# Two-layer token trunk with gated attention branches, causal convolution and normalization

A Trainium2 kernel in Tile, and a series of changes to it. Each change is traced through the code, then its result is given.

The kernel runs two layers over 256 tokens of width 1024, held as two 128-partition tiles `xs`, and ends with a final norm. In each layer `norm` scales the tokens, TensorE transposes them into `hTh` and `hTl` as high and low parts, and weight tiles streamed by the sync queue through the six `raw` slots are, all but the `w1` tiles, split the same way into `hi` and `lo`. The products feed two attention parts and a convolution, which are gated into `sg`, split into `mixh` and `mixl`, and multiplied by the output weights before being added to `xs`. ScalarE does activations and copies, VectorE and GpSimd do the elementwise work. Tracked dependencies between tile accesses order the engines and the DMAs, and a tile that needs an occupied slot of its tag waits until every access to the previous holder is done.

## The inputs

The reference program's inputs, by name, type and shape:

~~~text
x: float32 [1, 256, 1024]
norm_g: float32 [2, 1024]
w_in: float32 [2, 1024, 3612]
fox_b: float32 [2, 4]
conv_w: float32 [2, 31, 256]
conv_b: float32 [2, 256]
conv_ln_g: float32 [2, 256]
conv_ln_b: float32 [2, 256]
conv_pw: float32 [2, 256, 256]
cmp_pe_k: float32 [2, 32, 64]
cmp_pe_v: float32 [2, 32, 64]
cmp_k_w1: float32 [2, 2048, 256]
cmp_k_w2: float32 [2, 256, 64]
cmp_v_w1: float32 [2, 2048, 256]
cmp_v_w2: float32 [2, 256, 64]
w_out: float32 [2, 1024, 1024]
final_g: float32 [1024]
~~~

## The kernel

This version passes the check below.

~~~python
import math
from contextlib import ExitStack
import numpy as np
import concourse.bass as bass
import concourse.tile as tile
from concourse import mybir
from concourse._compat import with_exitstack
F32 = mybir.dt.float32
F32R = mybir.dt.float32r
AF = mybir.ActivationFunctionType
ALU = mybir.AluOpType
AX = mybir.AxisListType
PS = bass.MemoryType.PSUM
L, T, DM = 2, 256, 1024
RAW, HILO = 6, 8
LO_A, LO_B = "VVV", "VVV"
LO_S = "PPPPPPPPPPPPVVVVPPPPPPPP"
LO_O = "PPPPPPPP"
EPS = 1e-6
NEG = -1e30
GELU_C = math.sqrt(2.0 / math.pi)
FQ, FK, FV, FF, FG, GLU, CG = 0, 256, 512, 768, 772, 1028, 1540
NQ, NKC, NVC, NKS, NVS, NKW, NVW, NGL, NGT = 1796, 2308, 2436, 2564, 2692, 2820, 2948, 3076, 3100
HEAD_PERM = np.concatenate(
    [np.r_[j * 64:(j + 1) * 64, (4 + j) * 64:(5 + j) * 64] for j in range(4)])
def _r(a, n):
    return np.arange(a, a + n)
S_COLS = np.concatenate([
    _r(NKC, 128), _r(NVC, 128),
    _r(GLU, 128), _r(GLU + 256, 128), _r(GLU + 128, 128), _r(GLU + 384, 128),
    _r(NKW, 128), _r(NKS, 128),
    NQ + HEAD_PERM,
    _r(FQ, 256), _r(FK, 256),
    _r(FG, 256), _r(CG, 256), NGT + HEAD_PERM])
NS = len(S_COLS) // 128
A_COLS = np.concatenate([_r(NVS, 128), _r(NVW, 128), _r(NGL, 24)])
B_COLS = np.concatenate([_r(FV, 256), _r(FF, 4)])
NA, NB = len(A_COLS), len(B_COLS)
O_ROWS = np.concatenate([_r(0, 512), 512 + HEAD_PERM])
SM = {}
_o = 0
for _n, _w in (("cw", 62), ("cb", 2), ("lg", 2), ("lb", 2), ("pek", 32), ("pev", 32), ("fb", 4)):
    SM[_n] = (_o, _w)
    _o += _w
SM_N = _o
W2 = {"w2k": (0, 128), "w2v": (128, 128), "pw": (256, 512)}
W2_N = 768
CF = {}
_o = 0
for _n, _w in (("id", 128), ("tri", 512), ("cq", 256), ("sq", 256), ("ck", 256), ("sk", 256),
               ("cc", 16), ("sc", 16), ("s4", 32), ("vm", 8), ("val", 2), ("fx", 6), ("mk", 384), ("cm", 32)):
    CF[_n] = (_o, _w)
    _o += _w
CF_N = _o
def _consts():
    c = np.zeros((128, CF_N), np.float32)
    def put(n, a):
        o, w = CF[n]
        c[:, o:o + w] = a
    p = np.arange(128)
    put("id", np.eye(128))
    tri = np.zeros((128, 2, 256))
    for t in range(2):
        tri[:, t, :] = (p[:, None] + 128 * t) <= np.arange(256)[None, :]
    put("tri", tri.reshape(128, 512))
    inv = (np.float32(500000.0) ** (-np.arange(0, 16, 2, dtype=np.float32) / np.float32(16))).astype(np.float32)
    d = p % 64
    def tables(pos):
        ang = pos.astype(np.float32)[None, :] * inv[d % 8][:, None]
        rot = (d < 16)[:, None]
        cos = np.where(rot, np.cos(ang.astype(np.float64)), 1.0)
        sin = np.where(rot, np.sin(ang.astype(np.float64)), 0.0) * np.where(d < 8, -1.0, 1.0)[:, None]
        return cos.astype(np.float32), sin.astype(np.float32)
    cos, sin = tables(np.arange(256))
    put("cq", cos * np.float32(0.125))
    put("sq", sin * np.float32(0.125))
    put("ck", cos)
    put("sk", sin)
    cos, sin = tables(np.arange(16) * 16 + 31)
    put("cc", cos * np.float32(0.5))
    put("sc", sin * np.float32(0.5))
    put("s4", np.tile(np.eye(32), (4, 1)))
    vm = np.zeros((128, 4, 2))
    for g in range(2):
        for j in range(4):
            vm[g * 64 + j * 16:g * 64 + j * 16 + 16, j, g] = 0.5
    put("vm", vm.reshape(128, 8))
    put("val", np.stack([p >= 31, np.ones(128)], 1))
    i = p % 32
    put("fx", np.stack([i == 0, i == 1, (i == 2) | (i == 3), (i == 0) | (i == 1),
                        -1.0 * (i == 2), -1.0 * (i == 3)], 1))
    q = p[:, None]
    diag = np.where(q >= p[None, :], 0.0, NEG)
    put("mk", np.concatenate([diag, np.zeros((128, 128)), diag], 1))
    n = np.arange(16)[None, :]
    put("cm", np.concatenate([np.where((16 * n + 31 <= q + 128 * t) & (n < 15), 0.0, NEG) for t in range(2)], 1))
    return c
SWAP8 = list(range(8, 16)) + list(range(0, 8)) + list(range(16, 32))
@with_exitstack
def trunk(ctx, tc, a, out, dbg=None):
    nc = tc.nc
    ve, sc, gp, te = nc.vector, nc.scalar, nc.gpsimd, nc.tensor
    cp = ctx.enter_context(tc.tile_pool(name="cp", bufs=1))
    wp = ctx.enter_context(tc.tile_pool(name="wp", bufs=1))
    pp = ctx.enter_context(tc.tile_pool(name="pp", bufs=1, space=PS))
    xs = [cp.tile([128, DM], F32, name=f"x{t}", tag="x", bufs=2) for t in range(2)]
    def load_x(t):
        nc.sync.dma_start(xs[t], a["x"][t * 128:(t + 1) * 128])
    load_x(0)
    gB = []
    def load_g(src, nm):
        g = cp.tile([128, DM], F32, name=nm, tag="gB", bufs=1)
        nc.sync.dma_start(g, bass.AP(tensor=src.tensor, offset=src.offset, ap=[[0, 128], [1, DM]]))
        gB.append(g)
    cf = cp.tile([128, CF_N], F32, name="cf")
    nc.sync.dma_start(cf[:, 0:128], a["cf"][:, 0:128])
    def C(n, i=None):
        o, w = CF[n]
        return cf[:, o:o + w] if i is None else cf[:, o + i:o + i + 1]
    load_g(a["norm_g"][0], "g0")
    def raw(src, n, nm):
        w = wp.tile([128, 1024], F32, name=nm, tag="raw", bufs=RAW)
        nc.sync.dma_start(w[:, :n], src)
        return w[:, :n]
    def split(w, n, nm, eng):
        hi = wp.tile([128, 1024], F32R, name=nm + "h", tag="hi", bufs=HILO)[:, :n]
        lo = wp.tile([128, 1024], F32R, name=nm + "l", tag="lo", bufs=HILO)[:, :n]
        sc.copy(hi, w)
        eng = gp if eng == "P" else ve
        eng.tensor_tensor(lo, w, hi.bitcast(F32), op=ALU.subtract)
        return hi, lo
    def psum(tag, bufs, nm):
        return pp.tile([128, 512], F32, name=nm, tag=tag, bufs=bufs)
    def pz(nm):
        return psum("z", 2, nm)
    def pscore(nm):
        return psum("s", 3, nm)
    def ppt(nm):
        return psum("pt", 2, nm)
    def po(nm):
        return psum("o", 1, nm)
    ypad = cp.tile([128, 2, 286], F32, name="ypad")
    gp.memset(ypad[:, :, 0:30], 0.0)
    hTh = cp.tile([128, 8, 256], F32R, name="hTh")
    hTl = cp.tile([128, 8, 256], F32R, name="hTl")
    mixh, mixl = hTh, hTl
    mhalf = cp.tile([128, 2], F32, name="mhalf")
    gp.memset(mhalf, -0.5)
    def rsqrt(dst, src, n):
        ve.tensor_scalar(dst, src, EPS, None, op0=ALU.add)
        gp.tensor_tensor(dst, dst, mhalf[:, :n], op=ALU.pow)
    def flip(n):
        return (ve.tensor_copy, sc.copy)[n % 2]
    for l in range(L):
        def nm(s):
            return f"{s}_{l}"
        ms = cp.tile([128, 4], F32, name=nm("ms"), tag="ms", bufs=2)
        rs = cp.tile([128, 2], F32, name=nm("rs"), tag="rs", bufs=2)
        sm = cp.tile([128, SM_N], F32, name=nm("sm"), tag="sm", bufs=2)
        w2 = cp.tile([128, W2_N], F32, name=nm("w2"), tag="w2", bufs=1)
        def S(n):
            if n in W2:
                o, w = W2[n]
                return w2[:, o:o + w]
            o, w = SM[n]
            return sm[:, o:o + w]
        KS = ((0, 3), (3, 3), (6, 2))
        wA = [raw(a["wA"][l, :, k * NA:(k + n) * NA], n * NA, nm(f"wA{k}")) for k, n in KS]
        if l == 0:
            load_x(1)
        wB = [raw(a["wB"][l, :, k * NB:(k + n) * NB], n * NB, nm(f"wB{k}")) for k, n in KS]
        nc.sync.dma_start(sm, a["sm"][l])
        if l == 0:
            nc.sync.dma_start(cf[:, 128:], a["cf"][:, 128:])
        def norm(t, src, g):
            h = cp.tile([128, DM], F32, name=nm(f"h{t}"), tag="P", bufs=4)
            sc.activation(h[:, 0:512], src[:, 0:512], AF.Square, scale=1.0 / 32.0, accum_out=ms[:, 2 * t:2 * t + 1])
            ve.scalar_tensor_tensor(h[:, 512:], src[:, 512:], 1.0 / 1024.0, src[:, 512:], op0=ALU.mult,
                                    op1=ALU.mult, accum_out=ms[:, 2 * t + 1:2 * t + 2])
            r = rs[:, t:t + 1]
            ve.tensor_scalar(r, ms[:, 2 * t:2 * t + 1], ms[:, 2 * t + 1:2 * t + 2], EPS, op0=ALU.add, op1=ALU.add)
            gp.tensor_tensor(r, r, mhalf[:, 0:1], op=ALU.pow)
            for c in (slice(0, 512), slice(512, 1024)):
                ve.scalar_tensor_tensor(h[:, c], src[:, c], r, g[:, c], op0=ALU.mult, op1=ALU.mult)
            return h
        for t in range(2):
            h = norm(t, xs[t], gB[l])
            for k4 in range(2):
                p = ppt(nm(f"hp{t}{k4}"))
                for i in range(4):
                    k = k4 * 4 + i
                    te.transpose(p[:, i * 128:(i + 1) * 128], h[:, k * 128:(k + 1) * 128], C("id"))
                pv = p.rearrange("p (k c) -> p k c", k=4)
                dst = hTh[:, k4 * 4:k4 * 4 + 4, t * 128:(t + 1) * 128]
                sc.copy(dst, pv)
                ve.tensor_tensor(hTl[:, k4 * 4:k4 * 4 + 4, t * 128:(t + 1) * 128], pv,
                                 dst.bitcast(F32), op=ALU.subtract)
        wA = [split(w, n * NA, nm(f"wA{k}"), LO_A[i]) for i, (w, (k, n)) in enumerate(zip(wA, KS))]
        wB = [split(w, n * NB, nm(f"wB{k}"), LO_B[i]) for i, (w, (k, n)) in enumerate(zip(wB, KS))]
        vsw = cp.tile([128, 2, 256], F32, name=nm("vsw"), tag="vsw", bufs=1)
        fv = cp.tile([128, 2, 256], F32, name=nm("fv"), tag="fv", bufs=1)
        gl = cp.tile([128, 2, 24], F32, name=nm("gl"), tag="gl", bufs=1)
        ff = cp.tile([128, 2, 4], F32, name=nm("ff"), tag="ff", bufs=1)
        def mprod(t, w, n, name):
            p = pz(name)
            tok = slice(t * 128, (t + 1) * 128)
            for k in range(8):
                hi, lo = (x[:, (k % 3) * n:(k % 3 + 1) * n] for x in w[k // 3])
                te.matmul(p[:, :n], hTh[:, k, tok], hi, start=k == 0, stop=False)
                te.matmul(p[:, :n], hTh[:, k, tok], lo, start=False, stop=False)
                te.matmul(p[:, :n], hTl[:, k, tok], hi, start=False, stop=k == 7)
            return p
        for t in range(2):
            p = mprod(t, wA, NA, nm(f"pA{t}"))
            sc.copy(vsw[:, t, :], p[:, :256])
            sc.activation(gl[:, t, :], p[:, 256:280], AF.Tanh, scale=0.5)
            p = mprod(t, wB, NB, nm(f"pB{t}"))
            ve.tensor_copy(fv[:, t, :], p[:, :256])
            ve.tensor_tensor(ff[:, t, :], p[:, 256:260], S("fb"), op=ALU.add)
        gate = cp.tile([128, 2, 8, 3], F32, name=nm("gate"), tag="gate", bufs=1)
        for t in range(2):
            ve.tensor_scalar(gate[:, t].rearrange("p h b -> p (h b)"), gl[:, t, :], 1.0, 0.5,
                             op0=ALU.add, op1=ALU.mult)
            ve.tensor_scalar(gate[:, t, :, 0], gate[:, t, :, 0], C("val", t), None, op0=ALU.mult)
        ffv = ff.rearrange("p t h -> p (t h)")
        fa = cp.tile([128, 8], F32, name=nm("fa"), tag="fa", bufs=1)
        fe = cp.tile([128, 8], F32, name=nm("fe"), tag="fe", bufs=1)
        ls = cp.tile([128, 8], F32, name=nm("ls"), tag="ls", bufs=1)
        lsr = cp.tile([128, 512], F32, name=nm("lsr"), tag="ru", bufs=2)
        lsr = lsr[:, 0:256].rearrange("p (t h i) -> p t h i", t=2, h=4)
        ve.scalar_tensor_tensor(fa, ffv, -1.0, ffv, op0=ALU.mult, op1=ALU.max)
        sc.activation(fe, fa, AF.Exp, scale=-1.0)
        sc.activation(fe, fe, AF.Ln, bias=1.0)
        ve.scalar_tensor_tensor(ls, ffv, 0.0, fe, op0=ALU.min, op1=ALU.subtract)
        ve.tensor_copy(lsr.rearrange("p t h i -> p (t h) i"), ls.unsqueeze(2).broadcast_to([128, 8, 32]))
        pc = ppt(nm("pc"))
        for t in range(2):
            te.matmul(pc[:, :256], lsr[:, t].rearrange("p h i -> p (h i)"),
                      C("tri")[:, t * 256:(t + 1) * 256], start=t == 0, stop=t == 1)
        cc = cp.tile([128, 512], F32, name=nm("cc"), tag="rr", bufs=2)
        ch, cl = cc[:, 0:256].bitcast(F32R), cc[:, 256:512]
        cL = cp.tile([128, 256], F32R, name=nm("cL"), tag="cL", bufs=1)
        cR = cp.tile([128, 256], F32R, name=nm("cR"), tag="cR", bufs=1)
        ct = cp.tile([128, 512], F32, name=nm("ct"), tag="ru", bufs=2)
        ct, ct2 = ct[:, 0:256], ct[:, 256:512]
        sc.copy(ch, pc[:, :256])
        ve.tensor_tensor(cl, pc[:, :256], ch.bitcast(F32), op=ALU.subtract)
        ve.tensor_scalar(ct, ch.bitcast(F32), C("fx", 0), C("fx", 2), op0=ALU.mult, op1=ALU.add)
        ve.scalar_tensor_tensor(cL, cl, C("fx", 1), ct, op0=ALU.mult, op1=ALU.add)
        ve.tensor_scalar(ct2, ch.bitcast(F32), C("fx", 4), C("fx", 3), op0=ALU.mult, op1=ALU.add)
        ve.scalar_tensor_tensor(cR, cl, C("fx", 5), ct2, op0=ALU.mult, op1=ALU.add)
        def sprod2(i0):
            p = pz(nm(f"ps{i0}"))
            for i in range(2):
                w = raw(a["wS"][l, i0 + i], 1024, nm(f"wS{i0 + i}"))
                hi, lo = split(w, 1024, nm(f"wS{i0 + i}"), LO_S[i0 + i])
                hi = hi.rearrange("p (k c) -> p k c", k=8)
                lo = lo.rearrange("p (k c) -> p k c", k=8)
                o = p[:, i * 256:(i + 1) * 256]
                for k in range(8):
                    te.matmul(o, hi[:, k], hTh[:, k], start=k == 0, stop=False)
                    te.matmul(o, hi[:, k], hTl[:, k], start=False, stop=False)
                    te.matmul(o, lo[:, k], hTh[:, k], start=False, stop=k == 7)
            return p.rearrange("p (i t) -> p i t", i=2)
        def split_qk(hi, lo, x):
            sc.copy(hi, x)
            ve.tensor_tensor(lo, x, hi.bitcast(F32), op=ALU.subtract)
        def qk(o, qh, ql, kh, kl, start, stop=True):
            te.matmul(o, qh, kh, start=start, stop=False)
            te.matmul(o, qh, kl, start=False, stop=False)
            te.matmul(o, ql, kh, start=False, stop=stop)
        def rope(src, cos, sin, shape, name):
            r = cp.tile([128, 512], F32, name=nm(name + "r"), tag="rr", bufs=2)
            u = cp.tile([128, 512], F32, name=nm(name + "u"), tag="ru", bufs=2)
            n = int(np.prod(shape))
            if len(shape) == 2:
                rv = r[:, :n].rearrange("p (i t) -> p i t", i=shape[0])
                uv = u[:, :n].rearrange("p (i t) -> p i t", i=shape[0])
            else:
                rv, uv = r[:, :n], u[:, :n]
            ve.stream_shuffle(rv, src, SWAP8)
            ve.tensor_tensor(uv, src, cos, op=ALU.mult)
            ve.tensor_tensor(rv, rv, sin, op=ALU.mult)
            ve.tensor_tensor(uv, uv, rv, op=ALU.add)
            return uv
        def masked(o, x, m, mx):
            ve.tensor_tensor_reduce(o, x, m, -1.0, 3.0e38, ALU.add, ALU.min, mx)
        sg = cp.tile([128, 8, 256], F32, name=nm("sg"), tag="sg", bufs=1)
        def gate_tiles(i):
            p = sprod2(16 + 2 * i)
            u = cp.tile([128, 2, 256], F32, name=nm(f"tg{i}"), tag="tg", bufs=2)
            sc.activation(u, p, AF.Tanh, scale=0.5)
            ve.scalar_tensor_tensor(sg[:, 2 * i:2 * i + 2], u, 1.0, p, op0=ALU.add, op1=ALU.mult)
        def mixed(c0, n, src, scale, cols=slice(0, 256)):
            m = sg[:, c0:c0 + n, cols]
            ve.scalar_tensor_tensor(m, m, scale, src, op0=ALU.mult, op1=ALU.mult)
        def mix_split(c0, n, cols=slice(0, 256)):
            m = sg[:, c0:c0 + n, cols]
            h = mixh[:, c0:c0 + n, cols]
            sc.copy(h, m)
            ve.tensor_tensor(mixl[:, c0:c0 + n, cols], m, h.bitcast(F32), op=ALU.subtract)
        def conv_out():
            pt = po(nm("lnp"))
            st = cp.tile([128, 2, 6], F32, name=nm("st"), tag="st", bufs=1)
            mv = cp.tile([128, 2, 2], F32, name=nm("mv"), tag="mv", bufs=1)
            rv = cp.tile([128, 2], F32, name=nm("rv"), tag="rv", bufs=1)
            yn = cp.tile([128, 2, 256], F32, name=nm("yn"), tag="rr", bufs=2)
            for t in range(2):
                for c in (1, 0):
                    o = t * 256 + c * 128
                    te.transpose(pt[:, o:o + 128], yc[:, c, t * 128:(t + 1) * 128], C("id"))
                ve.bn_stats(st[:, t], pt[:, t * 256:(t + 1) * 256])
                ve.bn_aggr(mv[:, t], st[:, t])
            rsqrt(rv, mv[:, :, 1], 2)
            yield
            pn = ppt(nm("lnq"))
            for t in range(2):
                ve.tensor_scalar(yn[:, t], pt[:, t * 256:(t + 1) * 256], mv[:, t, 0:1], rv[:, t:t + 1],
                                 op0=ALU.subtract, op1=ALU.mult)
                for c in range(2):
                    te.transpose(pn[:, c * 256 + t * 128:c * 256 + t * 128 + 128], yn[:, t, c * 128:(c + 1) * 128],
                                 C("id"))
            yl = cp.tile([128, 2, 256], F32, name=nm("yl"), tag="rr", bufs=2)
            yt = cp.tile([128, 2, 256], F32, name=nm("yt"), tag="ru", bufs=2)
            for c in range(2):
                sc.activation(yl[:, c], pn[:, c * 256:(c + 1) * 256], AF.Identity, bias=S("lb")[:, c:c + 1],
                              scale=S("lg")[:, c:c + 1])
            sc.activation(yt, yl, AF.Tanh, scale=0.5)
            ve.scalar_tensor_tensor(yt, yt, 1.0, yl, op0=ALU.add, op1=ALU.mult)
            yield
            pw = S("pw").rearrange("p (k c) -> p k c", k=2)
            pcv = ppt(nm("pcv"))
            for c in range(2):
                for k in range(2):
                    te.matmul(pcv[:, c * 256:(c + 1) * 256], pw[:, k, c * 128:(c + 1) * 128], yt[:, k],
                              start=k == 0, stop=k == 1)
            yield
            mixed(2, 2, pcv.rearrange("p (i t) -> p i t", i=2), 0.25)
        def glu(i):
            p = sprod2(2 + 2 * i)
            th = cp.tile([128, 512], F32, name=nm(f"th{i}"), tag="tg", bufs=2)[:, 0:256]
            sc.activation(th, p[:, 1], AF.Tanh, scale=0.5)
            ve.scalar_tensor_tensor(ypad[:, i, 30:], th, 1.0, p[:, 0], op0=ALU.add, op1=ALU.mult)
        cw = cp.tile([128, 62], F32, name=nm("cw"), tag="cw", bufs=1)
        gp.tensor_scalar(cw, S("cw"), 0.5, None, op0=ALU.mult)
        yc = cp.tile([128, 2, 256], F32, name=nm("yc"), tag="yc", bufs=1)
        def conv(c):
            y = yc[:, c]
            ve.tensor_scalar(y, ypad[:, c, 0:256], cw[:, c * 31:c * 31 + 1], S("cb")[:, c:c + 1],
                             op0=ALU.mult, op1=ALU.add)
            for k in range(1, 31):
                ve.scalar_tensor_tensor(y, ypad[:, c, k:k + 256], cw[:, c * 31 + k:c * 31 + k + 1], y,
                                        op0=ALU.mult, op1=ALU.add)
        glu(0)
        glu(1)
        fqh, fql, fkh, fkl = (t_[:, i] for t_ in (
            cp.tile([128, 2, 2, 256], F32R, name=nm(n), tag="P", bufs=4) for n in ("fq", "fk")) for i in range(2))
        p = sprod2(12)
        sc.mul(fqh, p, 0.125)
        ve.scalar_tensor_tensor(fql, p, 0.125, fqh.bitcast(F32), op0=ALU.mult, op1=ALU.subtract)
        p = sprod2(14)
        sc.copy(fkh, p)
        ve.tensor_tensor(fkl, p, fkh.bitcast(F32), op=ALU.subtract)
        gate_tiles(0)
        ofx = po(nm("ofx"))
        ofv = ofx.rearrange("p (i t) -> p i t", i=2)
        for i in range(2):
            pts = []
            P = cp.tile([128, 2, 384], F32, name=nm(f"fP{i}"), tag="P", bufs=4)
            mx = cp.tile([128, 4], F32, name=nm(f"fmx{i}"), tag="mx", bufs=4)
            su = cp.tile([128, 4], F32, name=nm(f"fsu{i}"), tag="su", bufs=4)
            for g in range(2):
                h = 2 * i + g
                s = pscore(nm(f"fs{h}"))
                r = slice(g * 64, (g + 1) * 64)
                rh = slice(32 * h, 32 * h + 32)
                for o, n, qs in ((0, 128, slice(0, 128)), (128, 256, slice(128, 256))):
                    qk(s[:, o:o + n], fqh[r, i, qs], fql[r, i, qs], fkh[r, i, 0:n], fkl[r, i, 0:n], o == 0, False)
                    te.matmul(s[:, o:o + n], cL[rh, qs], cR[rh, 0:n], start=False, stop=o > 0)
                for b, cs in ((0, slice(0, 128)), (1, slice(128, 384))):
                    c = 2 * g + b
                    masked(P[:, g, cs], s[:, cs], C("mk")[:, cs], mx[:, c:c + 1])
                    sc.activation(P[:, g, cs], P[:, g, cs], AF.Exp, bias=mx[:, c:c + 1], scale=-1.0,
                                  accum_out=su[:, c:c + 1])
            ve.reciprocal(su, su)
            for g in range(2):
                for b, cs in ((0, slice(0, 128)), (1, slice(128, 384))):
                    c = 2 * g + b
                    ve.tensor_scalar(P[:, g, cs], P[:, g, cs], su[:, c:c + 1], None, op0=ALU.mult)
                pt = ppt(nm(f"fpt{i}{g}"))
                for b in range(3):
                    te.transpose(pt[:, b * 128:(b + 1) * 128], P[:, g, b * 128:(b + 1) * 128], C("id"))
                PT = cp.tile([128, 512], F32, name=nm(f"fPT{i}{g}"), tag="PT", bufs=4)
                flip(g)(PT[:, :384], pt[:, :384])
                pts.append(PT)
            for g in range(2):
                vc = slice((2 * i + g) * 64, (2 * i + g) * 64 + 64)
                te.matmul(ofv[g * 64:(g + 1) * 64, i, :], fv[:, 0, vc], pts[g][:, 0:256], start=i == 0, stop=False)
            for g in range(2):
                vc = slice((2 * i + g) * 64, (2 * i + g) * 64 + 64)
                te.matmul(ofv[g * 64:(g + 1) * 64, i, 128:256], fv[:, 1, vc], pts[g][:, 256:384],
                          start=False, stop=i == 1)
        mixed(0, 2, ofv, 0.5)
        load_g(a["norm_g"][1] if l == 0 else a["final_g"], nm("gn"))
        pkv = sprod2(0)
        nc.sync.dma_start(w2, a["w2"][l])
        hT = ppt(nm("hidT"))
        xps = []
        for i in range(2):
            xp = cp.tile([128, 16, 2, 16], F32, name=nm(f"xp{i}"), tag="xp", bufs=2)
            gp.memset(xp[:, :, :, 15:16], 0.0)
            pe = S(("pek", "pev")[i]).rearrange("p (j b) -> p j b", j=2)
            for g in range(2):
                for l2 in range(2):
                    r = slice(g * 64, (g + 1) * 64)
                    v = pkv[r, i, l2:]
                    v = bass.AP(tensor=v.tensor, offset=v.offset, ap=[list(v.ap[0]), [2, 16], [16, 15]])
                    ve.tensor_tensor(xp[l2 * 64:(l2 + 1) * 64, :, g, 0:15], v,
                                     pe[r, l2, :].unsqueeze(2).broadcast_to([64, 16, 15]), op=ALU.add)
            xps.append(xp)
        def compress(i):
            xp = xps[i]
            w1 = [raw(a["w1"][l, i, q], 1024, nm(f"w1{i}{q}")).rearrange("p (k c) -> p k c", k=4) for q in range(4)]
            xp = xp.rearrange("p l g n -> p l (g n)")
            ph = ppt(nm(f"ph{i}"))
            for q in range(4):
                for j in range(4):
                    te.matmul(ph[j * 32:(j + 1) * 32, :256], xp[:, q * 4 + j, :], w1[q][:, j, :],
                              start=q == 0, stop=q == 3)
            part = cp.tile([128, 256], F32, name=nm(f"part{i}"), tag="ru", bufs=2)
            sc.copy(part, ph[:, :256])
            for m in range(2):
                te.matmul(hT[:, i * 64 + m * 32:i * 64 + m * 32 + 32], part[:, m * 128:(m + 1) * 128], C("s4"),
                          start=True, stop=True)
        kh = cp.tile([128, 528], F32R, name=nm("kh"), tag="kh", bufs=1)
        kl = cp.tile([128, 528], F32R, name=nm("kl"), tag="kl", bufs=1)
        p = sprod2(6)
        ckb = C("ck").unsqueeze(1).broadcast_to([128, 2, 256])
        skb = C("sk").unsqueeze(1).broadcast_to([128, 2, 256])
        cqb = C("cq").unsqueeze(1).broadcast_to([128, 2, 256])
        sqb = C("sq").unsqueeze(1).broadcast_to([128, 2, 256])
        al = slice(None)
        kr = rope(p, ckb, skb, (2, 256), "k")
        for c, src in ((slice(0, 128), kr[:, 0, 128:256]), (slice(128, 256), kr[:, 0, 0:128]),
                       (slice(272, 528), kr[:, 1])):
            split_qk(kh[:, c], kl[:, c], src)
        qh = cp.tile([128, 4, 256], F32R, name=nm("qh"), tag="qh", bufs=1)
        ql = cp.tile([128, 4, 256], F32R, name=nm("ql"), tag="ql", bufs=1)
        compress(0)
        for i in range(2):
            p = sprod2(8 + 2 * i)
            q = rope(p, cqb, sqb, (2, 256), f"q{i}")
            split_qk(qh[:, 2 * i:2 * i + 2], ql[:, 2 * i:2 * i + 2], q)
            if i == 0:
                compress(1)
        hid = cp.tile([128, 128], F32, name=nm("hid"), tag="hid", bufs=1)
        g1 = cp.tile([128, 128], F32, name=nm("g1"), tag="g1", bufs=1)
        g2 = cp.tile([128, 128], F32, name=nm("g2"), tag="g2", bufs=1)
        gk = cp.tile([128, 2, 32], F32, name=nm("gk"), tag="gk", bufs=1)
        gv = cp.tile([128, 4, 4, 16], F32, name=nm("gv"), tag="gv", bufs=1)
        ve.tensor_copy(hid, hT[:, :128])
        ve.tensor_tensor(g1, hid, hid, op=ALU.mult)
        ve.tensor_scalar(g1, g1, 0.044715, 1.0, op0=ALU.mult, op1=ALU.add)
        ve.tensor_tensor(g1, g1, hid, op=ALU.mult)
        sc.activation(g2, g1, AF.Tanh, scale=GELU_C)
        ve.scalar_tensor_tensor(gk.rearrange("p m c -> p (m c)"), g2[:, 0:64], 1.0, hid[:, 0:64],
                                op0=ALU.add, op1=ALU.mult)
        hv = hid[:, 64:128].rearrange("p (m n) -> p m n", n=16)
        tv = g2[:, 64:128].rearrange("p (m n) -> p m n", n=16)
        ve.scalar_tensor_tensor(tv, tv, 1.0, hv, op0=ALU.add, op1=ALU.mult)
        ve.tensor_copy(gv, tv.unsqueeze(2).broadcast_to([128, 4, 4, 16]))
        pk = ppt(nm("pkv"))
        w2k = S("w2k").rearrange("p (m d) -> p m d", m=2)
        w2v = S("w2v").rearrange("p (m d) -> p m d", m=2)
        for g in range(2):
            for m in range(2):
                te.matmul(pk[g * 64:(g + 1) * 64, 0:16], w2k[:, m], gk[:, m, g * 16:(g + 1) * 16],
                          start=m == 0, stop=m == 1)
        for m in range(2):
            te.matmul(pk[:, 16:80], gv[:, 2 * m:2 * m + 2].rearrange("p g j n -> p (g j n)"), w2v[:, m],
                      start=m == 0, stop=m == 1)
        vbd = cp.tile([128, 4, 2, 64], F32, name=nm("vbd"), tag="vbd", bufs=1)
        kc = rope(pk[:, 0:16], C("cc"), C("sc"), (16,), "kc")
        split_qk(kh[:, 256:272], kl[:, 256:272], kc)
        ve.tensor_tensor(vbd.rearrange("p j g d -> p (j g) d"),
                         pk[:, 16:80].unsqueeze(1).broadcast_to([128, 8, 64]),
                         C("vm").unsqueeze(2).broadcast_to([128, 8, 64]), op=ALU.mult)
        conv(0)
        conv(1)
        gate_tiles(1)
        steps = conv_out()
        next(steps)
        for t in range(2):
            ops = po(nm(f"on{t}"))
            opv = ops.rearrange("p (j c) -> p j c", j=4)
            qs = slice(t * 128, (t + 1) * 128)
            pcm = cp.tile([128, 2, 4, 16], F32, name=nm(f"pcm{t}"), tag="pcm", bufs=2)
            nk = 128 * (t + 1)
            for j in range(4):
                P = cp.tile([128, 2, 2, nk], F32, name=nm(f"P{t}{j}"), tag="P", bufs=4)
                mx = cp.tile([128, 4], F32, name=nm(f"mx{t}{j}"), tag="mx", bufs=4)
                su = cp.tile([128, 4], F32, name=nm(f"su{t}{j}"), tag="su", bufs=4)
                for g in range(2):
                    r = slice(g * 64, (g + 1) * 64)
                    qq = qh[r, j, qs], ql[r, j, qs]
                    s = pscore(nm(f"sw{t}{j}{g}"))
                    if t == 0:
                        qk(s[:, 0:272], *qq, kh[r, 128:400], kl[r, 128:400], True)
                        br = (s[:, 0:128], s[:, 144:272])
                        msk = (C("mk")[:, 0:128], C("mk")[:, 0:128])
                        cm = s[:, 128:144]
                    else:
                        qk(s[:, 0:272], *qq, kh[r, 0:272], kl[r, 0:272], True)
                        s2 = pscore(nm(f"ss{t}{j}{g}"))
                        qk(s2[:, 0:256], *qq, kh[r, 272:528], kl[r, 272:528], True)
                        br = (s[:, 0:256], s2[:, 0:256])
                        msk = (C("mk")[:, 0:256], C("mk")[:, 128:384])
                        cm = s[:, 256:272]
                    for b in range(2):
                        c = 2 * g + b
                        masked(P[:, g, b], br[b], msk[b], mx[:, c:c + 1])
                        sc.activation(P[:, g, b], P[:, g, b], AF.Exp, bias=mx[:, c:c + 1], scale=-1.0,
                                      accum_out=su[:, c:c + 1])
                    ve.tensor_copy(pcm[:, g, j], cm)
                co = cp.tile([128, 2, 2], F32, name=nm(f"co{t}{j}"), tag="co", bufs=4)
                ve.reciprocal(su, su)
                gt = gate[:, t].rearrange("p (g j) b -> p g j b", g=2)[:, :, j]
                ve.tensor_tensor(co[:, :, 0], su.rearrange("p (g b) -> p g b", g=2)[:, :, 0], gt[:, :, 2],
                                 op=ALU.mult)
                ve.tensor_tensor(co[:, :, 1], su.rearrange("p (g b) -> p g b", g=2)[:, :, 1], gt[:, :, 1],
                                 op=ALU.mult)
                PT = []
                for g in range(2):
                    for b in range(2):
                        ve.tensor_scalar(P[:, g, b], P[:, g, b], co[:, g, b:b + 1], None, op0=ALU.mult)
                nb = 2 * (t + 1)
                for g in range(2):
                    Pg = P[:, g].rearrange("p b c -> p (b c)")
                    if t == 1 or g == 0:
                        pt = ppt(nm(f"pt{t}{j}{g}"))
                    o0 = 0 if t == 1 else g * 256
                    for b in range(nb):
                        te.transpose(pt[:, o0 + b * 128:o0 + (b + 1) * 128], Pg[:, b * 128:(b + 1) * 128], C("id"))
                    if t == 1 or g == 0:
                        PTt = cp.tile([128, 512], F32, name=nm(f"PT{t}{j}{g}"), tag="PT", bufs=4)
                    if t == 1 or g == 1:
                        sc.copy(PTt, pt)
                    PT.append(PTt[:, o0:o0 + nb * 128])
                blk = ((0, 128), (0, 0)) if t == 0 else ((1, 128), (0, 128), (0, 0), (1, 0))
                for b, (kt, vo) in enumerate(blk):
                    for g in range(2):
                        te.matmul(opv[g * 64:(g + 1) * 64, j], vsw[:, kt, vo + g * 64:vo + g * 64 + 64],
                                  PT[g][:, b * 128:(b + 1) * 128], start=b == 0 and j == 0, stop=False)
                next(steps, None)
            cmx = cp.tile([128, 8], F32, name=nm(f"cmx{t}"), tag="cmx", bufs=2)
            csu = cp.tile([128, 8], F32, name=nm(f"csu{t}"), tag="csu", bufs=2)
            pf = pcm.rearrange("p g j n -> p (g j) n")
            ve.tensor_tensor(pf, pf, C("cm")[:, 16 * t:16 * t + 16].unsqueeze(1).broadcast_to([128, 8, 16]),
                             op=ALU.add)
            ve.tensor_reduce(cmx, pf, axis=AX.X, op=ALU.max)
            ve.tensor_tensor(pf, pf, cmx.unsqueeze(2).broadcast_to([128, 8, 16]), op=ALU.subtract)
            sc.activation(pf, pf, AF.Exp)
            ve.tensor_reduce(csu, pf, axis=AX.X, op=ALU.add)
            ve.reciprocal(csu, csu)
            ve.tensor_tensor(csu, csu, gate[:, t, :, 0], op=ALU.mult)
            ve.tensor_tensor(pf, pf, csu.unsqueeze(2).broadcast_to([128, 8, 16]), op=ALU.mult)
            pt = ppt(nm(f"ptc{t}"))
            te.transpose(pt[:, 0:128], pcm.rearrange("p g j n -> p (g j n)"), C("id"))
            PTc = cp.tile([128, 128], F32, name=nm(f"PTc{t}"), tag="PTc", bufs=1)
            sc.copy(PTc, pt[:, 0:128])
            for j in range(4):
                te.matmul(opv[:, j], vbd[:, j].rearrange("p g d -> p (g d)"), PTc, start=False, stop=j == 3)
            if t == 0:
                gate_tiles(2)
                gate_tiles(3)
            mixed(4, 4, opv, 0.5, qs)
            if t == 0:
                mix_split(0, 4)
            mix_split(4, 4, qs)
        w = []
        for n in range(2):
            for k2 in range(4):
                r = raw(a["wo"][l, n, k2], 1024, nm(f"wo{n}{k2}"))
                hi, lo = split(r, 1024, nm(f"wo{n}{k2}"), LO_O[4 * n + k2])
                w.append((hi.rearrange("p (k c) -> p k c", k=2), lo.rearrange("p (k c) -> p k c", k=2)))
        for t in range(2):
            tok = slice(t * 128, (t + 1) * 128)
            for n in range(2):
                p = pz(nm(f"pw{t}{n}"))
                W = [[x[:, k % 2] for x in w[4 * n + k // 2]] for k in range(8)]
                for ks in (range(4), range(4, 8)):
                    for k in ks:
                        te.matmul(p, mixh[:, k, tok], W[k][0], start=k == 0, stop=False)
                        te.matmul(p, mixh[:, k, tok], W[k][1], start=False, stop=False)
                    for k in ks:
                        te.matmul(p, mixl[:, k, tok], W[k][0], start=False, stop=k == 7)
                cs = slice(n * 512, (n + 1) * 512)
                ve.tensor_tensor(xs[t][:, cs], p, xs[t][:, cs], op=ALU.add)
        if dbg:
            for n_, ap_ in (("hTh", hTh), ("vsw", vsw), ("fv", fv), ("gate", gate),
                            ("vbd", vbd), ("mixh", mixh), ("yc", yc), ("sg", sg)):
                if f"{n_}_{l}" in dbg:
                    nc.sync.dma_start(dbg[f"{n_}_{l}"], ap_.bitcast(F32) if ap_.dtype == F32R else ap_)
    for t in range(2):
        h = norm(t, xs[t], gB[L])
        for c in (slice(0, 512), slice(512, 1024)):
            nc.sync.dma_start(out[t * 128:(t + 1) * 128, c], h[:, c])
def _layout(inputs):
    i = {k: np.asarray(v) for k, v in inputs.items()}
    def ktile(w, k):
        return np.ascontiguousarray(w.reshape(L, k, 128, w.shape[-1]).transpose(0, 2, 1, 3))
    w = ktile(i["w_in"], 8)
    wS = np.ascontiguousarray(w[..., S_COLS].reshape(L, 128, 8, NS, 128).transpose(0, 3, 1, 2, 4)).reshape(
        L, NS, 128, 1024)
    wA = np.ascontiguousarray(w[..., A_COLS]).reshape(L, 128, 8 * NA)
    wB = np.ascontiguousarray(w[..., B_COLS]).reshape(L, 128, 8 * NB)
    wo = ktile(i["w_out"][:, O_ROWS, :], 8).reshape(L, 128, 4, 2, 2, 512)
    wo = np.ascontiguousarray(wo.transpose(0, 4, 2, 1, 3, 5)).reshape(L, 2, 4, 128, 1024)
    w1 = np.stack([ktile(i["cmp_k_w1"], 16), ktile(i["cmp_v_w1"], 16)], 1)
    w1 = np.ascontiguousarray(w1.reshape(L, 2, 128, 4, 1024).transpose(0, 1, 3, 2, 4))
    def chan(v):
        return v.reshape(L, 2, 128).transpose(0, 2, 1)
    def pe(v):
        v = v.reshape(L, 16, 2, 64).transpose(0, 3, 2, 1).reshape(L, 64, 32)
        return np.concatenate([v, v], axis=1)
    parts = {
        "w2k": ktile(i["cmp_k_w2"], 2).reshape(L, 128, 128), "w2v": ktile(i["cmp_v_w2"], 2).reshape(L, 128, 128),
        "pw": ktile(i["conv_pw"], 2).reshape(L, 128, 512),
        "cw": i["conv_w"].transpose(0, 2, 1).reshape(L, 2, 128, 31).transpose(0, 2, 1, 3).reshape(L, 128, 62),
        "cb": chan(i["conv_b"]), "lg": chan(i["conv_ln_g"]), "lb": chan(i["conv_ln_b"]),
        "pek": pe(i["cmp_pe_k"]), "pev": pe(i["cmp_pe_v"]),
        "fb": np.broadcast_to(i["fox_b"][:, None, :], (L, 128, 4)),
    }
    sm = np.ascontiguousarray(np.concatenate([parts[n] for n in SM], axis=2))
    w2 = np.ascontiguousarray(np.concatenate([parts[n] for n in W2], axis=2))
    return {
        "x": np.ascontiguousarray(i["x"].reshape(T, DM)), "norm_g": np.ascontiguousarray(i["norm_g"]),
        "final_g": np.ascontiguousarray(i["final_g"]), "wS": wS, "wA": wA, "wB": wB, "wo": wo, "w1": w1,
        "sm": sm, "w2": w2, "cf": _consts(),
    }
def kernel(**inputs):
    import concourse.bacc as _bacc
    from concourse.bass_utils import run_bass_kernel_spmd as _run
    nc = _bacc.Bacc("TRN2", target_bir_lowering=False, num_devices=1)
    arrays, aps = {}, {}
    for name, v in _layout(inputs).items():
        arrays[f"in_{name}"] = v
        aps[name] = nc.dram_tensor(f"in_{name}", v.shape, mybir.dt.from_np(v.dtype), kind="ExternalInput").ap()
    out = nc.dram_tensor("out", (T, DM), F32, kind="ExternalOutput").ap()
    with tile.TileContext(nc, schedule_with_timeline_sim=True) as tc:
        trunk(tc, aps, out)
    r = _run(nc, [arrays], core_ids=[0])
    return r.results[0]["out"].reshape(1, T, DM)
~~~

## The check

Each version is built for the chip and then run in the instruction-level simulator with its race detector on. The run must end, and the outputs must be finite and agree with the reference within bounds. A version can fail by a data race (a PSUM bank conflict among them), a semaphore race, a deadlock, NaN or inf, wrong values, a read of memory that it has not written, or a refusal by the build. The simulator fills memory that was never written with NaN and refuses most reads of bytes that still belong to an earlier tile. Tile gives a tile its slot at its first write; tiles of one tag take their slots in the order in which the code first writes them, while other ready work may be reordered; a deadlock over slots is found when the kernel is built.

## Change 1, to the kernel above

~~~diff
--- before.py
+++ after.py
@@ -14,7 +14,7 @@
 L, T, DM = 2, 256, 1024
 RAW, HILO = 6, 8
 LO_A, LO_B = "VVV", "VVV"
-LO_S = "PPPPPPPPPPPPVVVVPPPPPPPP"
+LO_S = "PPVVVPPPPPPPVVPPPPPPPPPP"
 LO_O = "PPPPPPPP"
 EPS = 1e-6
 NEG = -1e30
@@ -106,18 +106,19 @@
     xs = [cp.tile([128, DM], F32, name=f"x{t}", tag="x", bufs=2) for t in range(2)]
     def load_x(t):
         nc.sync.dma_start(xs[t], a["x"][t * 128:(t + 1) * 128])
+    gB = cp.tile([128, DM], F32, name="gB")
+    g_row = cp.tile([128, DM], F32, name="g_row", tag="P", bufs=4)
+    ones = cp.tile([1, 128], F32, name="ones")
+    nc.sync.dma_start(g_row[0:1], a["norm_g"][0:1])
+    gp.memset(ones, 1.0)
     load_x(0)
-    gB = []
-    def load_g(src, nm):
-        g = cp.tile([128, DM], F32, name=nm, tag="gB", bufs=1)
-        nc.sync.dma_start(g, bass.AP(tensor=src.tensor, offset=src.offset, ap=[[0, 128], [1, DM]]))
-        gB.append(g)
+    def load_g(src):
+        nc.sync.dma_start(gB, bass.AP(tensor=src.tensor, offset=src.offset, ap=[[0, 128], [1, DM]]))
     cf = cp.tile([128, CF_N], F32, name="cf")
     nc.sync.dma_start(cf[:, 0:128], a["cf"][:, 0:128])
     def C(n, i=None):
         o, w = CF[n]
         return cf[:, o:o + w] if i is None else cf[:, o + i:o + i + 1]
-    load_g(a["norm_g"][0], "g0")
     def raw(src, n, nm):
         w = wp.tile([128, 1024], F32, name=nm, tag="raw", bufs=RAW)
         nc.sync.dma_start(w[:, :n], src)
@@ -151,6 +152,10 @@
         gp.tensor_tensor(dst, dst, mhalf[:, :n], op=ALU.pow)
     def flip(n):
         return (ve.tensor_copy, sc.copy)[n % 2]
+    for c in range(2):
+        p = pz(f"g{c}")
+        te.matmul(p, ones, g_row[0:1, c * 512:(c + 1) * 512], start=True, stop=True)
+        sc.copy(gB[:, c * 512:(c + 1) * 512], p)
     for l in range(L):
         def nm(s):
             return f"{s}_{l}"
@@ -170,8 +175,6 @@
             load_x(1)
         wB = [raw(a["wB"][l, :, k * NB:(k + n) * NB], n * NB, nm(f"wB{k}")) for k, n in KS]
         nc.sync.dma_start(sm, a["sm"][l])
-        if l == 0:
-            nc.sync.dma_start(cf[:, 128:], a["cf"][:, 128:])
         def norm(t, src, g):
             h = cp.tile([128, DM], F32, name=nm(f"h{t}"), tag="P", bufs=4)
             sc.activation(h[:, 0:512], src[:, 0:512], AF.Square, scale=1.0 / 32.0, accum_out=ms[:, 2 * t:2 * t + 1])
@@ -184,7 +187,7 @@
                 ve.scalar_tensor_tensor(h[:, c], src[:, c], r, g[:, c], op0=ALU.mult, op1=ALU.mult)
             return h
         for t in range(2):
-            h = norm(t, xs[t], gB[l])
+            h = norm(t, xs[t], gB)
             for k4 in range(2):
                 p = ppt(nm(f"hp{t}{k4}"))
                 for i in range(4):
@@ -401,7 +404,7 @@
                 te.matmul(ofv[g * 64:(g + 1) * 64, i, 128:256], fv[:, 1, vc], pts[g][:, 256:384],
                           start=False, stop=i == 1)
         mixed(0, 2, ofv, 0.5)
-        load_g(a["norm_g"][1] if l == 0 else a["final_g"], nm("gn"))
+        load_g(a["norm_g"][1] if l == 0 else a["final_g"])
         pkv = sprod2(0)
         nc.sync.dma_start(w2, a["w2"][l])
         hT = ppt(nm("hidT"))
@@ -573,10 +576,11 @@
             if t == 0:
                 gate_tiles(2)
                 gate_tiles(3)
-            mixed(4, 4, opv, 0.5, qs)
+            for j in (0, 2):
+                mixed(4 + j, 2, opv[:, j:j + 2], 0.5, qs)
+                mix_split(4 + j, 2, qs)
             if t == 0:
                 mix_split(0, 4)
-            mix_split(4, 4, qs)
         w = []
         for n in range(2):
             for k2 in range(4):
@@ -602,7 +606,7 @@
                 if f"{n_}_{l}" in dbg:
                     nc.sync.dma_start(dbg[f"{n_}_{l}"], ap_.bitcast(F32) if ap_.dtype == F32R else ap_)
     for t in range(2):
-        h = norm(t, xs[t], gB[L])
+        h = norm(t, xs[t], gB)
         for c in (slice(0, 512), slice(512, 1024)):
             nc.sync.dma_start(out[t * 128:(t + 1) * 128, c], h[:, c])
 def _layout(inputs):
~~~

This change makes gB one tile, fills it for the first layer by a ones-by-g_row matmul and later by DMA, edits LO_S, drops the cf[:, 128:] load and splits the last mixed and mix_split calls into pairs. Two things are to be checked: whether gB holds the intended gain at each norm call, and whether every cf column read through C is written before that read.

The loop over `c` writes `gB[:, c * 512:(c + 1) * 512]` for c = 0 and 1, which is all 1024 columns. Each source is `ones` (one partition, 128 columns) times 512 columns of row 0 of `g_row`, so every partition receives `norm_g[0]`. `load_g` stands after a layer's two `norm` calls and before the next ones, so its DMA waits for their reads and the next reads wait for it. The norms see `norm_g[0]`, `norm_g[1]` and `final_g`.

`CF` places id at columns 0 to 127, tri at 128 to 639 and the remaining tables up to 2159. The only write to `cf` left is `nc.sync.dma_start(cf[:, 0:128], a["cf"][:, 0:128])`, and no other tile shares the slot of `cf`. The transposes read only id.

Next in code order the gate reads `C("val", t)`, columns 1736 and 1737, and then the `pc` matmuls read `C("tri")`. No instruction writes those columns, so there is no write to wait for and layer 0 reads bytes that were never filled. On a chip they would be arbitrary table values.

Verdict: it reads memory that it has not written, or goes out of bounds.

Result: the version read memory that it had not written, or went out of bounds.

~~~text
RuntimeError: Attempt to read data for sbuf tensor cf_72 (id: 11) accessed memory that's uninitialized
~~~

## Change 2, to the kernel above

~~~diff
--- before.py
+++ after.py
@@ -14,7 +14,7 @@
 L, T, DM = 2, 256, 1024
 RAW, HILO = 6, 8
 LO_A, LO_B = "VVV", "VVV"
-LO_S = "PPPPPPPPPPPPVVVVPPPPPPPP"
+LO_S = "PPVVVPPPPPPPVVPPPPPPPPPP"
 LO_O = "PPPPPPPP"
 EPS = 1e-6
 NEG = -1e30
@@ -106,18 +106,19 @@
     xs = [cp.tile([128, DM], F32, name=f"x{t}", tag="x", bufs=2) for t in range(2)]
     def load_x(t):
         nc.sync.dma_start(xs[t], a["x"][t * 128:(t + 1) * 128])
+    gB = cp.tile([128, DM], F32, name="gB")
+    g_row = cp.tile([128, DM], F32, name="g_row", tag="P", bufs=4)
+    ones = cp.tile([1, 128], F32, name="ones")
+    nc.sync.dma_start(g_row[0:1], a["norm_g"][0:1])
+    gp.memset(ones, 1.0)
     load_x(0)
-    gB = []
-    def load_g(src, nm):
-        g = cp.tile([128, DM], F32, name=nm, tag="gB", bufs=1)
-        nc.sync.dma_start(g, bass.AP(tensor=src.tensor, offset=src.offset, ap=[[0, 128], [1, DM]]))
-        gB.append(g)
+    def load_g(src):
+        nc.sync.dma_start(gB, bass.AP(tensor=src.tensor, offset=src.offset, ap=[[0, 128], [1, DM]]))
     cf = cp.tile([128, CF_N], F32, name="cf")
     nc.sync.dma_start(cf[:, 0:128], a["cf"][:, 0:128])
     def C(n, i=None):
         o, w = CF[n]
         return cf[:, o:o + w] if i is None else cf[:, o + i:o + i + 1]
-    load_g(a["norm_g"][0], "g0")
     def raw(src, n, nm):
         w = wp.tile([128, 1024], F32, name=nm, tag="raw", bufs=RAW)
         nc.sync.dma_start(w[:, :n], src)
@@ -151,6 +152,10 @@
         gp.tensor_tensor(dst, dst, mhalf[:, :n], op=ALU.pow)
     def flip(n):
         return (ve.tensor_copy, sc.copy)[n % 2]
+    for c in range(2):
+        p = pz(f"g{c}")
+        te.matmul(p, ones, g_row[0:1, c * 512:(c + 1) * 512], start=True, stop=True)
+        sc.copy(gB[:, c * 512:(c + 1) * 512], p)
     for l in range(L):
         def nm(s):
             return f"{s}_{l}"
@@ -170,6 +175,7 @@
             load_x(1)
         wB = [raw(a["wB"][l, :, k * NB:(k + n) * NB], n * NB, nm(f"wB{k}")) for k, n in KS]
         nc.sync.dma_start(sm, a["sm"][l])
+        early = {i: raw(a["wS"][l, i], 1024, nm(f"wS{i}")) for i in (2, 3)}
         if l == 0:
             nc.sync.dma_start(cf[:, 128:], a["cf"][:, 128:])
         def norm(t, src, g):
@@ -184,7 +190,7 @@
                 ve.scalar_tensor_tensor(h[:, c], src[:, c], r, g[:, c], op0=ALU.mult, op1=ALU.mult)
             return h
         for t in range(2):
-            h = norm(t, xs[t], gB[l])
+            h = norm(t, xs[t], gB)
             for k4 in range(2):
                 p = ppt(nm(f"hp{t}{k4}"))
                 for i in range(4):
@@ -252,7 +258,9 @@
         def sprod2(i0):
             p = pz(nm(f"ps{i0}"))
             for i in range(2):
-                w = raw(a["wS"][l, i0 + i], 1024, nm(f"wS{i0 + i}"))
+                w = early.get(i0 + i)
+                if w is None:
+                    w = raw(a["wS"][l, i0 + i], 1024, nm(f"wS{i0 + i}"))
                 hi, lo = split(w, 1024, nm(f"wS{i0 + i}"), LO_S[i0 + i])
                 hi = hi.rearrange("p (k c) -> p k c", k=8)
                 lo = lo.rearrange("p (k c) -> p k c", k=8)
@@ -401,7 +409,7 @@
                 te.matmul(ofv[g * 64:(g + 1) * 64, i, 128:256], fv[:, 1, vc], pts[g][:, 256:384],
                           start=False, stop=i == 1)
         mixed(0, 2, ofv, 0.5)
-        load_g(a["norm_g"][1] if l == 0 else a["final_g"], nm("gn"))
+        load_g(a["norm_g"][1] if l == 0 else a["final_g"])
         pkv = sprod2(0)
         nc.sync.dma_start(w2, a["w2"][l])
         hT = ppt(nm("hidT"))
@@ -573,10 +581,11 @@
             if t == 0:
                 gate_tiles(2)
                 gate_tiles(3)
-            mixed(4, 4, opv, 0.5, qs)
+            for j in (0, 2):
+                mixed(4 + j, 2, opv[:, j:j + 2], 0.5, qs)
+                mix_split(4 + j, 2, qs)
             if t == 0:
                 mix_split(0, 4)
-            mix_split(4, 4, qs)
         w = []
         for n in range(2):
             for k2 in range(4):
@@ -602,7 +611,7 @@
                 if f"{n_}_{l}" in dbg:
                     nc.sync.dma_start(dbg[f"{n_}_{l}"], ap_.bitcast(F32) if ap_.dtype == F32R else ap_)
     for t in range(2):
-        h = norm(t, xs[t], gB[L])
+        h = norm(t, xs[t], gB)
         for c in (slice(0, 512), slice(512, 1024)):
             nc.sync.dma_start(out[t * 128:(t + 1) * 128, c], h[:, c])
 def _layout(inputs):
~~~

This change makes gB one tile first filled by a ones-by-g_row matmul, requests wS tiles 2 and 3 early for sprod2, edits LO_S and does the last mixing in pairs. Two things are to be checked: whether the early tiles obtain raw slots with no wait cycle among six slots and the sync queue, and whether gB holds the intended gain at each norm call.

`RAW` is 6, and `wA` and `wB` take all six slots, so the two `early` DMAs wait until `split` has read two of those tiles. `split` needs its raw tile and one slot each of `hi` and `lo`, 8 slots for six weights. In front of it stands the `norm` loop, which needs `xs`, `gB` and `C("id")`; none of these comes from a transfer behind `early`. The `cf[:, 128:]` load may queue behind the two DMAs, but nothing up to the splits reads those columns. `glu(0)` calls `sprod2(2)` first, `early.get(i0 + i)` returns both tiles, and their splits free them. No slot waits on a later transfer.

The loop over `c` writes columns 0 to 511 and 512 to 1023 of `gB` as `ones` times row 0 of `g_row`, one contraction row, so each partition gets `norm_g[0]`. The DMA in `load_g` waits for the layer's two norms to read, and the following norms wait for it: `norm_g[1]`, then `final_g`.

`LO_S` keeps 24 letters, and the pairs at 4 + `j` cover chunks 4 to 7.

Verdict: it passes the check.

Result: the version passed the check.

## Change 3, to the kernel above

~~~diff
--- before.py
+++ after.py
@@ -154,6 +154,8 @@
     for l in range(L):
         def nm(s):
             return f"{s}_{l}"
+        hTh = cp.tile([128, 8, 256], F32R, name=nm("hTh"), tag="hTh", bufs=1)
+        hTl = cp.tile([128, 8, 256], F32R, name=nm("hTl"), tag="hTl", bufs=1)
         ms = cp.tile([128, 4], F32, name=nm("ms"), tag="ms", bufs=2)
         rs = cp.tile([128, 2], F32, name=nm("rs"), tag="rs", bufs=2)
         sm = cp.tile([128, SM_N], F32, name=nm("sm"), tag="sm", bufs=2)
@@ -178,7 +180,7 @@
             ve.scalar_tensor_tensor(h[:, 512:], src[:, 512:], 1.0 / 1024.0, src[:, 512:], op0=ALU.mult,
                                     op1=ALU.mult, accum_out=ms[:, 2 * t + 1:2 * t + 2])
             r = rs[:, t:t + 1]
-            ve.tensor_scalar(r, ms[:, 2 * t:2 * t + 1], ms[:, 2 * t + 1:2 * t + 2], EPS, op0=ALU.add, op1=ALU.add)
+            gp.tensor_scalar(r, ms[:, 2 * t:2 * t + 1], ms[:, 2 * t + 1:2 * t + 2], EPS, op0=ALU.add, op1=ALU.add)
             gp.tensor_tensor(r, r, mhalf[:, 0:1], op=ALU.pow)
             for c in (slice(0, 512), slice(512, 1024)):
                 ve.scalar_tensor_tensor(h[:, c], src[:, c], r, g[:, c], op0=ALU.mult, op1=ALU.mult)
~~~

This change allocates hTh and hTl anew in each layer while mixh and mixl stay bound to the outer tiles, and moves the tensor_scalar on r in norm to GpSimd. Two things are to be checked: whether mixh and mixl are fully written before the output matmuls read them, and whether all tiles of cp and wp together fit in an SBUF partition.

`mixh, mixl = hTh, hTl` binds the outer tiles. In layer 0 `mix_split(0, 4)` fills chunks 0 to 3 over 256 columns, and `mix_split(4, 4, qs)` fills chunks 4 to 7 for both token halves, so layer 0's output matmuls find all of both tiles written.

The outer tiles carry no `tag=`, so their tags are their names, `hTh` and `hTl`. The new calls name the same tags with `bufs=1`. Each tag keeps one slot of 8 × 256 × 4 = 8192 bytes, so the SBUF footprint is unchanged. However, three tiles now follow one another in that slot.

Layer 0's `hTh` holds it until the last `sprod2`, in `gate_tiles(3)`. The outer tile takes it at `mix_split(0, 4)` and is accessed again by layer 1's `mix_split` and output matmuls, so it keeps the slot until then. Layer 1's `hTh` needs the slot at `sc.copy(dst, pv)`. Layer 1's mixing needs `sg`, hence `sprod2`, which reads that `hTh`. Holder and requester wait for each other, while transposes awaiting the copy fill both `pt` slots.

Verdict: it deadlocks.

Result: the version deadlocked.

~~~text
DeadlockException: Deadlock detected!
Tile hTh_1_1993 (needed by I-2024, InstTensorCopy from kernel.py::197) is waiting for a slot of tag 'hTh' of pool 'cp' (bufs=1); all of that tag's slots are held by hTh_73.
Tile wS4_1h_2288 (needed by I-2290, InstTensorCopy from kernel.py::128) is waiting for a slot of tag 'hi' of pool 'wp' (bufs=8); all of that tag's slots are held by wA0_1h_2054, wA3_1h_2058, wA6_1h_2062, wB0_1h_2066, wB3_1h_2070, wB6_1h_2074, wS2_1h_2224, wS3_1h_2254.
Tile wS16_1_2478 (needed by I-2479, InstDMACopy from kernel.py::123) is waiting for a slot of tag 'raw' of pool 'wp' (bufs=6); all of that tag's slots are held by wS12_1_2352, wS13_1_2382, wS14_1_2415, wS15_1_2445, wS4_1_2286, wS5_1_2316.
[cut]
~~~

## Change 4, on top of change 2

~~~diff
--- before.py
+++ after.py
@@ -258,9 +258,7 @@
         def sprod2(i0):
             p = pz(nm(f"ps{i0}"))
             for i in range(2):
-                w = early.get(i0 + i)
-                if w is None:
-                    w = raw(a["wS"][l, i0 + i], 1024, nm(f"wS{i0 + i}"))
+                w = raw(a["wS"][l, i0 + i], 1024, nm(f"wS{i0 + i}"))
                 hi, lo = split(w, 1024, nm(f"wS{i0 + i}"), LO_S[i0 + i])
                 hi = hi.rearrange("p (k c) -> p k c", k=8)
                 lo = lo.rearrange("p (k c) -> p k c", k=8)
@@ -360,6 +358,8 @@
                 ve.scalar_tensor_tensor(y, ypad[:, c, k:k + 256], cw[:, c * 31 + k:c * 31 + k + 1], y,
                                         op0=ALU.mult, op1=ALU.add)
         glu(0)
+        if l == 0:
+            nc.sync.dma_start(cf[:, 128:], a["cf"][:, 128:])
         glu(1)
         fqh, fql, fkh, fkl = (t_[:, i] for t_ in (
             cp.tile([128, 2, 2, 256], F32R, name=nm(n), tag="P", bufs=4) for n in ("fq", "fk")) for i in range(2))
~~~

This change makes sprod2 load every wS tile itself, leaving the early tiles without a reader, and adds a load of cf[:, 128:] between glu(0) and glu(1) in the first layer. Two things are to be checked: whether the early tiles give their raw slots back to later raw calls, and whether the added cf write is ordered against all reads through C around it.

Each layer now writes eight `raw` tiles before `sprod2` asks for one: three of `wA`, three of `wB` and two `early` ones, over 6 slots. The `early` DMAs take slots that the splits of `wA` and `wB` return. An `early` tile has a single access, its own DMA, and a slot is released when all accesses to its tile are done. Both slots therefore come back when those transfers complete, and the tiles 2 and 3 that `sprod2` loads need no event behind them.

The first `cf[:, 128:]` load still stands ahead of `norm`. The added one overlaps the reads of `C("val", t)`, `C("tri")` and `C("fx", ...)` that precede it, and those of mk, ck, sk, cq, sq, s4, cc, sc, vm and cm that follow. The Trainium skill page "DMA: Bandwidth & Descriptors" says one queue does not order two DMAs' writes, only a completion semaphore does. The tracked dependencies supply such waits against the first load, the earlier reads and the later reads. The earlier reads depend on nothing behind the added load, and both loads carry the same bytes.

Verdict: it passes the check.

Result: the version passed the check.

## Change 5, on top of change 2

~~~diff
--- before.py
+++ after.py
@@ -152,10 +152,6 @@
         gp.tensor_tensor(dst, dst, mhalf[:, :n], op=ALU.pow)
     def flip(n):
         return (ve.tensor_copy, sc.copy)[n % 2]
-    for c in range(2):
-        p = pz(f"g{c}")
-        te.matmul(p, ones, g_row[0:1, c * 512:(c + 1) * 512], start=True, stop=True)
-        sc.copy(gB[:, c * 512:(c + 1) * 512], p)
     for l in range(L):
         def nm(s):
             return f"{s}_{l}"
~~~

This change deletes the loop that multiplies ones by g_row and copies the result into gB, and leaves the g_row load, the ones memset and load_g in place. Two things are to be checked: whether g_row, now without a reader, gives its slot of tag P back to later tiles, and whether gB is written before the first layer's norm reads it.

`g_row` is the first tile written in tag `P`, which has `bufs=4`. Its only access is now the DMA into `g_row[0:1]`, so its slot is free again once that transfer completes. The next tiles of the tag are the two `h` tiles of `norm`, then fq and fk. The first three of these find the other slots, and fk is the fifth tile of the tag, which needs one returned. Nothing holds `g_row`, so the tag keeps moving.

`gB` is allocated once, in a slot that no other tile shares. After the deletion its only writer is `load_g`, whose sole call in the layer body comes after `mixed(0, 2, ofv, 0.5)`. In layer 0 both calls `norm(t, xs[t], gB)` stand before that line.

Their `ve.scalar_tensor_tensor(h[:, c], src[:, c], r, g[:, c], op0=ALU.mult, op1=ALU.mult)` reads `g`, which is `gB`. The read comes first in the code, so the later DMA is ordered behind it and cannot supply the data. Layer 0's first norm reads `gB` before anything has written it; on a chip the gains would be leftover bytes.

Verdict: it reads memory that it has not written, or goes out of bounds.

Result: the version read memory that it had not written, or went out of bounds.

~~~text
RuntimeError: Attempt to read data for sbuf tensor gB_66 (id: 8) accessed memory that's uninitialized
~~~

## Change 6, to the kernel above

~~~diff
--- before.py
+++ after.py
@@ -170,8 +170,6 @@
             load_x(1)
         wB = [raw(a["wB"][l, :, k * NB:(k + n) * NB], n * NB, nm(f"wB{k}")) for k, n in KS]
         nc.sync.dma_start(sm, a["sm"][l])
-        if l == 0:
-            nc.sync.dma_start(cf[:, 128:], a["cf"][:, 128:])
         def norm(t, src, g):
             h = cp.tile([128, DM], F32, name=nm(f"h{t}"), tag="P", bufs=4)
             sc.activation(h[:, 0:512], src[:, 0:512], AF.Square, scale=1.0 / 32.0, accum_out=ms[:, 2 * t:2 * t + 1])
~~~

This change deletes the first-layer DMA that loads cf[:, 128:] and keeps the load of cf[:, 0:128]. Two things are to be checked: whether C("id") finds its whole range written before the transposes in the norm loop, and whether the columns behind C("val"), C("tri"), C("fx") and the later tables are written before they are read.

`CF` starts with id, 128 columns at offset 0, so `C("id")` is `cf[:, 0:128]`. The DMA `nc.sync.dma_start(cf[:, 0:128], a["cf"][:, 0:128])` writes exactly that range on all 128 partitions. The 16 transposes of layer 0's norm loop read it and wait for that DMA through the tracked dependency. This place holds.

The remaining entries of `CF` begin at 128 and end at 2159: tri 128 to 639, the rope tables 640 to 1695, s4 and vm to 1735, val 1736 and 1737, fx 1738 to 1743, then mk and cm. With the second DMA gone, no line writes any of these 2032 columns. `cf` is the only tile of its tag, so no earlier tile left data there either.

Layer 0 reaches `C("val", t)` in the second `ve.tensor_scalar` on `gate`, then `C("tri")` as the moving operand of the `pc` matmuls, then `C("fx", 0)` and its neighbours. With no write to order against, these reads find bytes nobody filled. A chip would compute gates, masks and rotations from arbitrary values.

Verdict: it reads memory that it has not written, or goes out of bounds.

Result: the version read memory that it had not written, or went out of bounds.

~~~text
RuntimeError: Attempt to read data for sbuf tensor cf_67 (id: 8) accessed memory that's uninitialized
~~~

## Change 7, on top of change 4

~~~diff
--- before.py
+++ after.py
@@ -358,8 +358,6 @@
                 ve.scalar_tensor_tensor(y, ypad[:, c, k:k + 256], cw[:, c * 31 + k:c * 31 + k + 1], y,
                                         op0=ALU.mult, op1=ALU.add)
         glu(0)
-        if l == 0:
-            nc.sync.dma_start(cf[:, 128:], a["cf"][:, 128:])
         glu(1)
         fqh, fql, fkh, fkl = (t_[:, i] for t_ in (
             cp.tile([128, 2, 2, 256], F32R, name=nm(n), tag="P", bufs=4) for n in ("fq", "fk")) for i in range(2))
~~~

This change removes the load of cf[:, 128:] that stood between glu(0) and glu(1) in the first layer. Two things are to be checked: whether a load of cf[:, 128:] precedes every read of those columns through C, and whether the raw slots of the early tiles, which sprod2 does not read, become free for its own wS loads.

The version it starts from holds two loads of `cf[:, 128:]`. The one that stays is in the `if l == 0:` block ahead of `norm`, behind `early` in code order. The first reads of those columns are `C("val", t)`, `C("tri")` and `C("fx", ...)`, all further down, and each waits for that DMA. The later tables, mk, ck, sk, cq, sq, s4, cc, sc, vm and cm, come after them. No other tile shares the slot of `cf` and nothing rewrites it, so layer 1 reads the same bytes. Columns 0 to 127 have their own DMA.

`wA` and `wB` fill the 6 `raw` slots, and the `early` DMAs take two that the splits return. Those splits need their raw tiles, `hi` and `lo` slots (8 for six weights) and the engines behind the `norm` loop, which reads only id from `cf`. They therefore never wait for the load that stands behind `early`. An `early` tile has one access, its DMA, and releases its slot on completion. `sprod2` then loads tiles 2 and 3 into free slots, and no wait points at a later transfer.

Verdict: it passes the check.

Result: the version passed the check.
